# A change to a kernel

A Trainium2 kernel in Tile. Each change is traced through the code before it is run; then its result is given, and at the end why.

## The inputs

From the reference program:

~~~python
D_MODEL = 1024
BATCH = 1
SEQ = 1024
DEPTH = 2
GRID_W = 64
CTX_LEN = 256
Q_BLOCK = 128
ROPE_THETA = 10000.0
EPS = 1e-6
N_MOD = 6
MLA_HEADS = 8
MLA_NOPE = 64
MLA_ROPE = 32
MLA_V = 64
MLA_Q_RANK = 384
MLA_KV_RANK = 256
POOL_WINDOWS = (2, 4, 8, 16)
POOL_WIDTH = 512
POOL_GROUP = POOL_WIDTH // len(POOL_WINDOWS)
MIX0_IN = MLA_Q_RANK + MLA_KV_RANK + MLA_ROPE + POOL_WIDTH
MIX0_OUT = MLA_HEADS * MLA_V + POOL_WIDTH
GQA_HEADS = 8
GQA_KV_HEADS = 2
GQA_HEAD_DIM = 128
GQA_GROUP = GQA_HEADS // GQA_KV_HEADS
GQA_Q_W = GQA_HEADS * GQA_HEAD_DIM
GQA_KV_W = GQA_KV_HEADS * GQA_HEAD_DIM
D_FF = 2816
CONV_W = 3
N_EVEN = (DEPTH + 1) // 2
N_ODD = DEPTH // 2
kernel_name = 'hybrid_mla_pool_gqa_convffn_dit'
_drawn_inputs = setup_inputs
def setup_inputs(seed: int = 0) -> dict:
    key = jax.random.key(seed)
    ks = iter(jax.random.split(key, 32))
    D = D_MODEL
    def normal(shape, scale=1.0):
        return jax.random.normal(next(ks), shape, jnp.float32) * scale
    def gain(shape):
        return 1.0 + 0.05 * normal(shape)
    return {
        'x': normal((BATCH, SEQ, D)),
        'c': normal((BATCH, D)),
        'ctx': normal((BATCH, CTX_LEN, D)),
        'c_ctx': normal((D,)),
        'w_mod': normal((DEPTH, D, N_MOD * D), D ** -0.5),
        'b_mod': normal((DEPTH, N_MOD * D), 0.02),
        'mix0_w_in': normal((N_EVEN, D, MIX0_IN), D ** -0.5),
        'mla_g_q': gain((N_EVEN, MLA_Q_RANK)),
        'mla_w_uq': normal((N_EVEN, MLA_Q_RANK, MLA_HEADS * (MLA_NOPE + MLA_ROPE)), MLA_Q_RANK ** -0.5),
        'mla_g_kv': gain((N_EVEN, MLA_KV_RANK)),
        'mla_w_uk': normal((N_EVEN, MLA_KV_RANK, MLA_HEADS * MLA_NOPE), MLA_KV_RANK ** -0.5),
        'mla_w_uv': normal((N_EVEN, MLA_KV_RANK, MLA_HEADS * MLA_V), MLA_KV_RANK ** -0.5),
        'pool_w': normal((N_EVEN, len(POOL_WINDOWS), POOL_GROUP, POOL_GROUP), POOL_GROUP ** -0.5),
        'pool_scale': gain((N_EVEN, POOL_WIDTH)),
        'mix0_w_out': normal((N_EVEN, MIX0_OUT, D), MIX0_OUT ** -0.5),
        'gqa_w_in': normal((N_ODD, D, GQA_Q_W + 2 * GQA_KV_W), D ** -0.5),
        'gqa_g_q': gain((N_ODD, GQA_HEAD_DIM)),
        'gqa_g_k': gain((N_ODD, GQA_HEAD_DIM)),
        'gqa_w_out': normal((N_ODD, GQA_Q_W, D), GQA_Q_W ** -0.5),
        'ffn_w_up': normal((DEPTH, D, 2 * D_FF), D ** -0.5),
        'ffn_conv_w': normal((DEPTH, CONV_W, D_FF), CONV_W ** -0.5),
        'ffn_conv_b': normal((DEPTH, D_FF), 0.02),
        'ffn_w_down': normal((DEPTH, D_FF, D), D_FF ** -0.5),
        'g_final': gain((D,)),
    }
def setup_inputs(seed=0):
    import zlib
    import numpy as np
    out = dict(_drawn_inputs(seed))
    spreads = {}
    factors = {'ctx': 3.414,
     'mla_g_q': 8.0,
     'mla_g_kv': 5.288,
     'gqa_g_q': 8.0,
     'gqa_g_k': 8.0,
     'ffn_conv_b': 5.111}
    for name, (base, spread) in spreads.items():
        noise = np.random.default_rng([zlib.crc32(name.encode()), seed]).standard_normal(out[name].shape)
        drawn = base * np.exp(spread * noise) if base else spread * noise
        out[name] = __import__('jax').numpy.asarray(drawn.astype(out[name].dtype))
    for name, factor in factors.items():
        out[name] = (out[name] * factor).astype(out[name].dtype)
    return out
~~~

## The kernel

This version passes the check below. Parts that the changes do not touch are left out, as marked.

~~~python
from itertools import cycle, repeat
import numpy as np
import concourse.bass as bass
import concourse.tile as tile
from concourse import mybir
F32 = mybir.dt.float32
F32R = mybir.dt.float32r
BF16 = mybir.dt.bfloat16
AF = mybir.ActivationFunctionType
ALU = mybir.AluOpType
AX = mybir.AxisListType
PSUM = bass.MemoryType.PSUM
D = 1024
NLAT = 1024
NCTX = 256
T = NLAT + NCTX
# ... lines 17 to 22 left out
LATE = 2
# ... lines 24 to 27 left out
ENGINES = {mybir.EngineType.PE, mybir.EngineType.DVE, mybir.EngineType.Activation, mybir.EngineType.Pool}
CH = {0: (0, 512), 1: (512, 512), 2: (1024, 256)}
# ... lines 30 to 32 left out
def f32(ap):
    return ap.bitcast(F32)
def backbone(tc, a):
    nc = tc.nc
    V, S, P, PE, dma = nc.vector, nc.scalar, nc.gpsimd, nc.tensor, nc.sync
    live = []
    def pool(name, bufs, side, space=None):
        kw = {} if space is None else {"space": space}
        if space is None:
# ... lines 42 to 49 left out
    def mm3(out, pairs, first=True, last=True):
        n = 3 * len(pairs)
        i = 0
        for (wh, wl), (xh, xl) in pairs:
            for w, x in ((wh, xh), (wh, xl), (wl, xh)):
                PE.matmul(out, w, x, start=first and i == 0, stop=last and i == n - 1)
                i += 1
    cpool, _ = pool("const", 1, "left")
    ident = cpool.tile([128, 128], F32, name="ident")
    cols = cpool.tile([128, NCOL], F32, name="cols")
# ... lines 60 to 64 left out
    mods = [cpool.tile([128, 48, 2], F32, name=f"mod{l}") for l in (0, 1)]
    mod = {(l, w): mods[l][:, :, w] for l in (0, 1) for w in (0, 1)}
    V.memset(f32(ones), 1.0)
    V.memset(f32(sel), 0.0)
    V.memset(f32(sel[:, 112:128]), 1.0)
    V.memset(epst, EPS)
    wpool, _ = pool("w", 1, "left")
    def wload(src, n=1024, p=None, tag="w", bufs=2, halves=True):
# ... lines 73 to 79 stand in the diff
                return hi, lo
            def low(eng=V):
                eng.tensor_sub(lo[:, :n], raw[:, :n], f32(hi[:, :n]))
                return hi, lo
            if act:
                S.copy(hi[:, :n], raw[:, :n])
            else:
                P.tensor_scalar(out=hi[:, :n], in0=raw[:, :n], scalar1=1.0, scalar2=0.0, op0=ALU.mult, op1=ALU.add)
            return low if later else low()
        return split
    def small_split(hi, lo, src, n):
        def high(c):
            P.tensor_scalar(out=hi[:, c], in0=src[:, c], scalar1=1.0, scalar2=0.0, op0=ALU.mult, op1=ALU.add)
        def low(c):
            P.tensor_sub(lo[:, c], src[:, c], f32(hi[:, c]))
        return [lambda f=f, c=slice(o, min(o + 256, n)): f(c) for o in range(0, n, 256) for f in (high, low)]
# ... lines 96 to 99 left out
    class Tmp:
# ... lines 101 to 104 left out
        def __call__(self, tag, n, dt=F32):
# ... lines 106 to 108 left out
            if tag in self.turn:
                p = self.turn[tag].pop(0)
                self.turn[tag].append(p)
                bufs = bufs if p is self.p else 1
# ... lines 113 to 116 left out
    def newton(v, ss, n, width, tmp, dst):
        S.activation(v, ss, AF.Identity, scale=1.0 / width, bias=epst[:, 0:1])
        ln = tmp("y", n)
        S.activation(ln, v, AF.Ln)
        S.activation(dst, ln, AF.Exp, scale=-0.5)
        def rest():
            V.tensor_mul(ln, dst, dst)
            V.scalar_tensor_tensor(out=v, in0=ln, scalar=-0.5, in1=v, op0=ALU.mult, op1=ALU.mult)
            V.scalar_tensor_tensor(out=dst, in0=v, scalar=1.5, in1=dst, op0=ALU.add, op1=ALU.mult)
        return rest
    def add_squares(xs, n, tmp, eng=None, acc=None):
        for j, x in enumerate(xs):
            if acc is None:
                acc = tmp("x", n)
                S.activation(acc, x, AF.Square)
            else:
                sq = tmp("y", n)
                S.activation(sq, x, AF.Square)
                (eng or (V if j >= len(xs) - 2 else P)).tensor_add(acc, acc, sq)
        return acc
    def squares(xs, n, tmp, eng=None, acc=None):
        acc = add_squares(xs, n, tmp, eng, acc)
        hi, lo = tmp.pair(n)
        S.copy(hi, acc)
        V.tensor_sub(lo, acc, f32(hi))
        return acc, hi, lo
    def total(sq, n, psb):
        _, hi, lo = sq
        bank = psb("ss")[:, :n]
        PE.matmul(bank, ones, hi, start=True, stop=False)
        PE.matmul(bank, ones, lo, start=False, stop=True)
        return bank
    def rms_of(sq, n, width, tmp, psb, dst):
        newton(sq[0], total(sq, n, psb), n, width, tmp, dst)()
    def rms(xs, n, width, tmp, psb, dst):
        rms_of(squares(xs, n, tmp), n, width, tmp, psb, dst)
    def norm(xs, n, tmp, psb):
        r = tmp("r", n)
        rms(xs, n, D, tmp, psb, r)
        return r
    def modulate(xs, r, n, m, first, tmp, dsts):
        for k, (x, dst) in enumerate(zip(xs, dsts)):
            for f in modulate1(k, x, r, n, m, first, tmp, dst):
                f()
    def modulate1(k, x, r, n, m, first, tmp, dst, pool=True, tag=None):
        even = k % 2 == 0 or not pool
        hi, lo = dst
# ... lines 164 to 166 left out
        def scale():
            t.append(tmp(tag or ("y" if even else "z"), n))
            if even:
                V.scalar_tensor_tensor(out=t[0], in0=x, scalar=sc, in1=r, op0=ALU.mult, op1=ALU.mult)
            else:
                P.tensor_mul(t[0], x, r)
                P.tensor_scalar(out=t[0], in0=t[0], scalar1=sc, scalar2=sh, op0=ALU.mult, op1=ALU.add)
        def high():
            if even:
                S.activation(hi, t[0], AF.Identity, bias=sh)
            else:
                S.copy(hi, t[0])
        def low():
            if even:
                V.scalar_tensor_tensor(out=lo, in0=t[0], scalar=sh, in1=f32(hi), op0=ALU.add, op1=ALU.subtract)
            else:
                V.tensor_sub(lo, t[0], f32(hi))
        return scale, high, low
    rowp, _ = pool("row", 1, "left")
# ... lines 186 to 195 left out
    def load_silc(tile_of):
        sil = []
        for w in (0, 1):
            sil.append(tile_of(f"silc{w}"))
            dma.dma_start(sil[w], d_sil[w].partition_broadcast(128))
        return sil
    def mod_load(l, n, k, wm=None):
        if wm is None:
            wm = wpool.tile([128, D], F32, name="wm", tag="raw", bufs=2)
        dma.dma_start(wm, a["wmod"][l, n * 8 + k])
        return wm
    def mod_cols(l, n, k, whos, wm=None, spare="y"):
        i = n * 8 + k
        wm = wm or mod_load(l, n, k)
        for j, w in enumerate(whos):
# ... lines 211 to 214 left out
            V.tensor_tensor_reduce(
                out=out, in0=wm, in1=silc[w], op0=ALU.mult, op1=ALU.add,
                scale=1.0, scalar=bmod[:, l, i : i + 1], accum_out=mod[l, w][:, i : i + 1],
            )
            if n in (1, 4):
                P.tensor_scalar(out=mod[l, w][:, i : i + 1], in0=mod[l, w][:, i : i + 1], scalar1=1.0, scalar2=1.0, op0=ALU.mult, op1=ALU.add)
    cqp, close_cqp = pool("cqp", 1, "left")
    raws, low = {}, {}
    def low_tile(dt):
        return cqp.tile([128, 512], dt, name="low", tag="low", bufs=25)
    def raw_of(mt, c):
        c0, n = CH[c]
        if mt > 6:
            if (mt, "row") not in raws:
                raws[mt, "row"] = row(1, name="raw")
            return raws[mt, "row"][:, c0 : c0 + n]
        if (mt, c) not in raws:
# ... lines 232 to 236 left out
    def low_of(mts, c):
        if c < 2:
            for mt in mts:
                low[mt, c] = low_tile(F32R), low_tile(F32R)
        else:
            t = [low_tile(F32R).rearrange("p (i n) -> p i n", i=2) for _ in mts]
            low[mts[0], c], low[mts[1], c] = (t[0][:, 0], t[1][:, 0]), (t[0][:, 1], t[1][:, 1])
            if len(mts) > 2:
                low[mts[2], c] = t[2][:, 0], t[2][:, 1]
        return [low[mt, c] for mt in mts]
    hp, close_hp = pool("h0", 1, "left")
    def alloc_h(p, c, bufs):
        n = CH[c][1]
        if n == 512:
            return [tuple(p.tile([128, 512], F32R, name="h", tag="h", bufs=bufs) for _ in "hl") for _ in range(8)]
        res = []
        for _ in range(4):
            t = [p.tile([128, 2, 256], F32R, name="h", tag="h", bufs=bufs) for _ in "hl"]
# ... lines 255 to 258 left out
        return ps.tile([128, 512], F32, name=name, tag="b", bufs=8)
    xp, close_xp = pool("xin", 1, "right")
    tmp = Tmp(xp, x=2, y=2, z=2, hi=2, lo=2, r=2, mrow=1)
    xin, H = {}, {}
    win = {}
    order = [4, 5, 6, 7, 8, 9, 3, 2, 1, 0]
    def getw(i, **kw):
        if i < len(order) and order[i] not in win:
# ... lines 267 to 273 stand in the diff
            prow = prows[mt] = row(0, name="prow")
            V.memset(prow[:, 0:PADL], 0.0)
            V.memset(prow[:, PADL + NLAT : PADC], 0.0)
            V.memset(prow[:, PADC + NCTX : PADW], 0.0)
        c0, n = CH[c]
        if mt < 4:
            o = PADL + c0 if c < 2 else PADC
            S.copy(prows[mt][:, o : o + n], b)
# ... lines 282 to 290 stand in the diff
        evac(mt, c, mm_part(mt, c))
    def load_x(c):
        c0, n = CH[c]
        xin[c] = []
        for k in range(8):
            if k % 2 == 0:
                if c == 2:
                    t2 = xp.tile([128, 512], F32, name="xin", tag="xin", bufs=4)
                    dma.dma_start(t2, a["xc"][:, k : k + 2, :])
                elif c == 0 or k < 4:
                    t2 = row(k // 2 % 2, name="xin")
            if c == 1 and k > 3:
                xin[c].append(hp.tile([128, 512], F32, name="xin", tag="h", bufs=40))
                dma.dma_start(xin[c][k], a["xl"][k, :, c0 : c0 + n])
                continue
            t = t2[:, k % 2 * n : k % 2 * n + n]
            if c < 2:
                dma.dma_start(t, a["xl"][k, :, c0 : c0 + n])
            xin[c].append(t)
    def load_mod(n, half):
        res = []
        for k in range(8):
            res.append(hp.tile([128, 512], F32, name="wn", tag="h", bufs=40))
            dma.dma_start(res[-1], a["wmodn"][n, half, k])
        return res
    def mod_rows(ws):
        b = psb("mod")[:2]
        for k in range(8):
            PE.matmul(b, scol[:, k, :], ws[k], start=k == 0, stop=k == 7)
        t = tmp("mrow", 512)[:2]
        S.copy(t, b)
        return t
    def mod_turn(n, half, t, one):
        b = psb("turn")
        for m in range(4):
            PE.transpose(b[:, 2 * m : 2 * m + 2], t[:, m * 128 : m * 128 + 128], ident[:2, :2])
# ... lines 327 to 330 left out
    def scaled(c, r):
        for x in xin[c]:
            V.tensor_mul(x, x, r)
    def shifted(c, ks):
        n, m = CH[c][1], mod[0, c // 2]
        if c not in H:
            H[c] = alloc_h(hp, c, 40)
        for k in ks:
            x, (hi, lo) = xin[c][k], H[c][k]
            sh, sc = m[:, k : k + 1], m[:, 8 + k : 9 + k]
            t = tmp("z", n)
            S.activation(hi, x, AF.Identity, scale=sc, bias=sh)
            P.tensor_scalar(out=t, in0=x, scalar1=sc, scalar2=sh, op0=ALU.mult, op1=ALU.add)
# ... lines 344 to 348 left out
    dma.dma_start(scol, a["ccol"])
    srow = wpool.tile([128, 1024], F32, name="srow", tag="raw", bufs=2)[:2]
    dma.dma_start(srow, a["cvec"])
# ... lines 352 to 356 left out
    dma.dma_start(ident, a["ident"])
    dma.dma_start(bmod, a["bmod"])
    g10 = load_mod(1, 0)
    dma.dma_start(d_sil, srow)
# ... lines 361 to 367 left out
    scaled(0, r)
# ... lines 369 to 372 left out
    split(4)
    split(5)
# ... lines 375 to 377 left out
    for t, nm in ((cols, "cols"), (convw, "convw")):
        dma.dma_start(t, a[nm])
    def parts(mts, c, ks, banks):
        for k in ks:
            for mt in mts:
                if mt not in banks:
                    banks[mt] = psb()[:, : CH[c][1]]
                mm3(banks[mt], [(wk(win[mt], k), H[c][k])], first=k == 0, last=k == 7)
        if ks[-1] == 7:
            for mt in mts:
                evac(mt, c, banks[mt])
    t0 = mod_rows(g01)
    bk = {}
    parts((4, 5), 0, range(4), bk)
    mod_turn(0, 1, t0, 0.0)
    split(6)
# ... lines 394 to 399 left out
    parts((6,), 0, range(4), bk)
# ... lines 401 to 405 left out
    parts((4, 5, 6), 0, range(4, 6), bk)
    ss1 = total(sq1, 512, psb)
    scaled(2, r2)
    rest1 = newton(sq1[0], ss1, 512, D, tmp, r1)
    parts((4, 5, 6), 0, range(6, 8), bk)
# ... lines 411 to 413 left out
    scaled(1, r1)
    shifted(1, range(8))
    parts((4, 5, 6), 2, range(8), {})
    parts((4, 5, 6), 1, range(8), {})
# ... lines 418 to 421 left out
    tmp = Tmp(tp, x=3, y=2, hi=2, lo=2, r=1)
    edge = tp.tile([128, 4, 16], F32, name="edge")
    dma.dma_start(edge, a["edge"])
    rt = tp.tile([128, 2, NLAT], F32, name="rt")
    dma.dma_start(rt, a["rt"])
    d_qr = tc.dram_tile([4, 128, T], F32, name="d_qr")
    d_kr = tc.dram_tile([2, 32, T], F32, name="d_kr")
    d_po = tc.dram_tile([4, 2, 128, T], F32, name="d_po")
    jobs = [(0, n, k) for n in (2, 3) for k in range(8)]
    ph = tp.tile([128, 512], F32R, name="ph")
    pl = tp.tile([128, 512], F32R, name="pl")
    class LowRank:
        def __init__(self, mts, width, gcol, c):
            self.mts, self.width, self.gcol, self.c, self.n = mts, width, gcol, c, CH[c][1]
            self.xs = [raw_of(mt, c) for mt in mts]
            self.sq = squares(self.xs, self.n, tmp, V)
        def sum(self):
            self.ss = total(self.sq, self.n, psb)
# ... lines 440 to 453 stand in the diff
            cs, sn = rt[:rows, 0, c0 : c0 + n], rt[:rows, 1, c0 : c0 + n]
            res = []
            for x, y, op in ((e, o, ALU.subtract), (o, e, ALU.add)):
                r, r2 = tmp("x", n)[:rows], tmp("y", n)[:rows]
                V.tensor_mul(r, x, cs)
                V.tensor_mul(r2, y, sn)
                eng.tensor_tensor(out=r, in0=r, in1=r2, op=op)
                res.append(r)
        else:
            res = [e, o]
        def rest():
            ps = [[t[:rows] for t in tmp.pair(n)] for _ in res]
            for r, (hi, _) in zip(res, ps):
                S.copy(hi, r)
            for i, (r, (hi, lo)) in enumerate(zip(res, ps)):
                V.tensor_sub(lo, r, f32(hi))
                dma.dma_start(dst(i, 0), f32(hi[:keep]))
                dma.dma_start(dst(i, 1), f32(lo[:keep]))
        return rest
    class PoolOut:
        def __init__(self, g):
            self.g, self.x, self.b = g, {}, {}
        def parts(self, c):
            o = PADL + CH[c][0] if c < 2 else PADC
            x = prows[self.g][:, o : o + CH[c][1]]
            hi, lo = self.x[c] = tmp.pair(CH[c][1]) if c < 2 else (tmp("x", CH[c][1], F32R), tmp("y", CH[c][1], F32R))
            S.copy(hi, x)
            V.tensor_sub(lo, x, f32(hi))
        def product(self, c):
            self.b[c] = psb()[:, : CH[c][1]]
            mm3(self.b[c], [(wk((ph, pl), self.g), self.x[c])])
        def out(self, c):
            c0, n = CH[c]
            sc = cols[:, PSC + self.g : PSC + self.g + 1]
            hi, lo = tmp("x", n, F32R), tmp("y", n, F32R)
            S.activation(hi, self.b[c], AF.Identity, scale=sc)
            V.scalar_tensor_tensor(out=lo, in0=self.b[c], scalar=sc, in1=f32(hi), op0=ALU.mult, op1=ALU.subtract)
            dma.dma_start(d_po[self.g, 0, :, c0 : c0 + n], f32(hi))
            dma.dma_start(d_po[self.g, 1, :, c0 : c0 + n], f32(lo))
    wqk = {}
    def qk(j, bank):
        res = []
        for x, (src, k0, nk) in enumerate(((Q, 0, 3), (KV, 3, 2))):
            for c in (2, 0, 1):
                def piece(x=x, src=src, k0=k0, nk=nk, c=c):
                    c0, n = CH[c]
                    b = bank()[:, :n]
                    mm3(b, [(wk(wqk[j], k0 + k), low[src[k], c]) for k in range(nk)])
                    parts = []
# ... lines 503 to 518 stand in the diff
        prow = prows[mt]
        wd = WINDOWS[mt]
        cur, step = prow, 1
        while step < wd:
            h0 = 1 if step == 1 else step // 2
            nxt = row(1, name="psum")
            if step == 1:
                P.tensor_add(nxt[:, 1:PADW], prow[:, 0 : PADW - 1], prow[:, 1:PADW])
# ... lines 527 to 531 left out
        def rest():
            for s0, n in ((PADL, NLAT), (PADC, NCTX)):
                V.tensor_mul(cur[:, s0 : s0 + 8], cur[:, s0 : s0 + 8], edge[:, mt, 0:8])
                V.tensor_mul(cur[:, s0 + n - 8 : s0 + n], cur[:, s0 + n - 8 : s0 + n], edge[:, mt, 8:16])
                V.scalar_tensor_tensor(
                    out=prow[:, s0 : s0 + n], in0=cur[:, s0 : s0 + n], scalar=1.0 / wd, in1=prow[:, s0 : s0 + n],
                    op0=ALU.mult, op1=ALU.subtract,
                )
        return rest
    def mod_stream(n):
        b = [psb("mod")[:2] for _ in (0, 1)]
        ws = {}
        def load(k):
            if k < 8:
                ws[k] = wpool.tile([128, 1024], F32, name="wn", tag="raw", bufs=2)
                dma.dma_start(ws[k], a["wmodg"][n, k])
        def step(k):
            for h in (0, 1):
                PE.matmul(b[h], scol[:, k, :], ws[k][:, h * 512 : h * 512 + 512], start=k == 0, stop=k == 7)
            load(k + 1)
        def end():
            ts = []
            for h in (0, 1):
                ts.append(tmp("y", 512)[:2])
                S.copy(ts[h], b[h])
            return lambda: [mod_turn(2 + n, h, t, 0.0) for h, t in enumerate(ts)]
# ... lines 558 to 561 left out
    def bg():
        if loaded:
            loaded.pop(0)()
        if jobs:
            j = jobs.pop(0)
            wm = mod_load(*j, tp.tile([128, D], F32, name="wm", tag="wm", bufs=1))
            loaded.append(lambda: mod_cols(*j, (0, 1), wm))
    in_order = tc.manual_schedule(engines=ENGINES)
    in_order.__enter__()
    getw(3)
    split(7)
# ... lines 573 to 717 stand in the diff
    po[2].out(1)
    bg()
    close_hp()
    kqp, close_kqp = pool("kq", 1, "left")
    heads = {i: [[kqp.tile([128, T], F32R, name=f"{x}{i}{z}") for z in "hl"] for x in "qk"] for i in (2, 0, 1)}
    for _, k in heads.values():
# ... lines 724 to 750 stand in the diff
    po[0].out(1)
    in_order.__exit__(None, None, None)
    close_tp()
    close_modp()
    ap, close_ap = pool("att0", 1, "right")
    vt = [ap.tile([128, 8, 128], F32R, name=f"v{t}") for t in range(10)]
    d_al = tc.dram_tile([3, 128, T], F32, name="d_al")
    class Attn:
        def __init__(self, p, psp, half, prob):
            self.p, self.ps, self.half, self.prob = p, psp, half, prob
            self.now, self.exps, self.early, self.units, self.late, self.fill = 0, [], [], [], [], []
        def bank(self, tag="S"):
            return self.ps.tile([128, 512], F32, name=tag, tag=tag, bufs={"S": 4, "T": 3}[tag])
        def slot(self, scores=None):
# ... lines 765 to 769 left out
            if self.exps and self.exps[0][0] < self.now:
                _, n, f = self.exps.pop(0)
                f()
                if n < 512 and self.exps and self.exps[0][0] < self.now and self.exps[0][1] < 512:
                    self.exps.pop(0)[2]()
            for f in todo:
                f()
            first = self.units.pop(0)[1]() if self.units and self.units[0][0]() else None
            if len(self.late) >= LATE or (first is None and self.late):
                self.late.pop(0)()
            if first:
                self.late.append(first)
            if self.fill:
                self.fill.pop(0)()
# ... lines 784 to 786 left out
        def stage(self, qat, kh, kl, q0, lat, sc, *weigh):
            plan = [[(0, 0)], [(0, 512)], [(0, 1024), (1, 1024)], [(1, 0)], [(1, 512)]] if lat else [[(0, 1024), (1, 1024)]]
            rows = [self.Row(self, i, 3 if lat else 1, *sc(i)) for i in (0, 1)]
            if not lat:
                pc = wpool.tile([128, 1024], F32, name="pc", tag="raw", bufs=2)
                for i in (0, 1):
                    rows[i].p = pc[:, i * NCTX : i * NCTX + NCTX]
            for pieces in plan:
                def scores(pieces=pieces):
                    t = self.bank()
                    todo = []
                    for n, (i, kc) in enumerate(pieces):
                        o = t if len(pieces) == 1 else t[:, n * 256 : n * 256 + 256]
                        qh, ql = qat(q0 + i * 128)
                        ks = slice(kc, kc + o.shape[-1])
                        PE.matmul(o, qh, kh[:, ks], start=True, stop=False)
                        PE.matmul(o, qh, kl[:, ks], start=False, stop=False)
                        PE.matmul(o, ql, kh[:, ks], start=False, stop=True)
# ... lines 805 to 808 left out
        class Row:
            def __init__(self, at, i, n, scale, neg):
                self.at, self.i, self.n, self.scale, self.neg = at, i, n, scale, neg
                self.parts, self.ready = [], None
                self.mx = at.p.tile([128, 4], F32, name="mx", tag="mx", bufs=8)
                self.sm = at.p.tile([128, 4], F32, name="sm", tag="sm", bufs=8)
                self.p = None
            def piece(self, s, kc):
                mx, n, at = self.mx, self.n, self.at
                j = len(self.parts)
                self.parts.append((s, kc))
# ... lines 820 to 824 left out
                if isinstance(self.neg, float):
                    V.tensor_scalar(out=mx[:, 3:4], in0=mx[:, 0:1], scalar1=self.neg, scalar2=0.0, op0=ALU.mult, op1=ALU.add)
                else:
                    V.tensor_mul(mx[:, 3:4], mx[:, 0:1], self.neg)
                parts = self.parts if self.i == 0 else sorted(self.parts, key=lambda x: x[0].shape[-1])
                for j, (s, kc) in enumerate(parts):
                    at.exps.append((at.now, s.shape[-1], lambda s=s, kc=kc, j=j: self.exp(s, kc, j)))
            def exp(self, s, kc, j):
                if self.p is None:
                    self.p = self.at.prob()
                o = self.p[:, kc : kc + s.shape[-1]] if self.n > 1 else self.p
                S.activation(o, s, AF.Exp, scale=self.scale, bias=self.mx[:, 3:4], accum_out=self.sm[:, j : j + 1])
                if j == self.n - 1:
                    self.at.early.append(self.normalise)
            def normalise(self):
# ... lines 840 to 843 left out
                P.tensor_scalar(out=self.p, in0=self.p, scalar1=sm[:, 3:4], scalar2=1.0, op0=ALU.mult, op1=ALU.mult)
                self.ready = self.at.now
        def weigh(self, rows, kts, pv, done):
# ... lines 847 to 850 left out
            for u in range(0, n, 2):
                def first(u=u):
# ... lines 853 to 860 left out
                    def second():
                        if u == 0:
                            out.append(self.ps.tile([128, 256], F32, name="pv", tag="pv", bufs=1))
                        for j in (0, 1):
# ... lines 865 to 867 left out
                            for x, (st, mv) in enumerate(ops):
                                PE.matmul(out[0], st, mv, start=(u + j == 0 and x == 0), stop=(u + j == n - 1 and x == len(ops) - 1))
# ... lines 870 to 873 left out
    def vpart(t, bank):
        t0 = t % 4 * 128
        b = bank()
        mm3(b, [(tuple(x[:, t0 : t0 + 128] for x in low[KV[k], t // 4]), tuple(x[:, k * 512 : k * 512 + 512] for x in wv)) for k in range(2)])
        b4 = b.rearrange("p (h d) -> p h d", d=64)
        his = [vt[t][:, par::2, par * 64 : par * 64 + 64] for par in (0, 1)]
        for par in (0, 1):
            S.copy(his[par], b4[:, par::2, :])
# ... lines 882 to 889 left out
    ring = [row(0, name="p")] + [row(1, name="p") for _ in (0, 1)] + [ap.tile([128, T], F32, name=f"p{i}") for i in (0, 1)]
    def prob():
        ring.append(ring.pop(0))
        return ring[-1][:, :T]
    HB = 40
    class Ring:
        def __init__(self):
            self.pools = [(cqp, "low", 25)]
# ... lines 898 to 900 left out
        def tile(self, shape, dt, name, tag, bufs):
            p, tag, n = self.pools[next(self.turn[name])]
            return p.tile(shape, dt, name=name, tag=tag, bufs=n)
    at = Attn(ap, psS, lambda name: ap.tile([128, 512], F32R, name=name, tag=name, bufs=LATE + 1), prob)
# ... lines 905 to 907 left out
    at.fill += [lambda t=t: vpart(t, lambda: at.bank("T")) for t in range(NV, 10)]
    A = {}
    def operand(c, k):
        hi, lo = A[c][k]
        src = f32(lo) if k < 3 else al[:, CH[c][0] : CH[c][0] + CH[c][1]]
        if k < 3:
            dma.dma_start(src, d_al[k, :, CH[c][0] : CH[c][0] + CH[c][1]])
        return small_split(hi, lo, src, CH[c][1])
    def operands(c):
        c0, n = CH[c]
        A[c] = alloc_h(hp, c, HB)
        for k in range(4, 8):
            for z, t in enumerate(A[c][k]):
                dma.dma_start(f32(t), d_po[k - 4, z, :, c0 : c0 + n])
        return [f for k in range(3) for f in operand(c, k)]
    class Out:
# ... lines 924 to 930 left out
        def split(self, i, act=False, **kw):
            if i < len(self.jobs):
                self.w[i] = self.w[i](act, **kw)
        def some(self, i, c, bank, u, n):
            if u == 0:
                self.b[i, c] = bank()[:, : CH[c][1]]
# ... lines 937 to 940 left out
        def update(self, i, c):
            x, m, mt = xs_of(c)[self.jobs[i][1]], mod[self.l, 1 if c == 2 else 0], self.jobs[i][1]
            V.scalar_tensor_tensor(out=x, in0=self.b[i, c], scalar=m[:, 16 + mt : 17 + mt], in1=x, op0=ALU.mult, op1=ALU.add)
    hp = Ring()
    out0 = Out(0, a["wout0"], ((0, 2), (1,)), A, (4, 5, 6, 7, 0, 1, 2, 3))
    for h in range(8):
        j, i = h // 2, h % 2
        if i == 0:
            if j < 3:
                wqk[j + 1] = wload(a["wqk"][j + 1], 640)
                at.fill += [lambda: None] * 4
                wqk[j + 1] = wqk[j + 1](small=at.fill)
            else:
                out0.load(0)
# ... lines 955 to 961 stand in the diff
        def pv(t, h=h):
            return (vt[t][:, h, :],)
        def done(q0, last, i=i, j=j):
            def f(out):
                d0, s0 = i * 64, 64 - i * 64
                t = ap.tile([128, 256], F32, name="vo", tag="vo", bufs=1)
                S.copy(t, out)
                o = al[d0 : d0 + 64, q0 : q0 + 256]
                P.tensor_scalar(out=o, in0=t[s0 : s0 + 64, :], scalar1=1.0, scalar2=0.0, op0=ALU.mult, op1=ALU.add)
                P.tensor_add(o, o, t[d0 : d0 + 64, :])
                if last and i == 1 and j < 3:
                    dma.dma_start(d_al[j], al[:, :T])
                    if j == 2:
                        at.fill += operands(0) + operands(2)
                if i == 1 and j == 3 and q0 in (256, 1024):
                    at.fill[:0] = [lambda fs=operand(q0 // 512, 3): [f() for f in fs]]
            return f
        ks = tuple(x[0:96, :] for x in heads[h % 3][1])
        def qat(q, h=h):
            return tuple(x[0:96, q : q + 128] for x in heads[h % 3][0])
        for q0 in (0, 256, 1024, 512, 768):
            if q0 == 1024:
                at.stage(qat, *ks, q0, False, lambda i: (SC0, -SC0), (8, 9), pv, done(q0, False))
            else:
                at.stage(qat, *ks, q0, True, lambda i: (SC0, -SC0), range(10), pv, done(q0, q0 == 768))
    at.fill[:0] = [lambda i=i, c=c, u=u: out0.some(i, c, at.bank, u, 2) for i in (0, 1) for c in (0, 2) for u in (0, 2, 4, 6)]
    at.flush()
    while at.fill:
        at.fill.pop(0)()
# ... lines 991 to 993 left out
    xlp, _ = pool("x", 1, "left")
    xl = [xlp.tile([128, NLAT], F32, name=f"x{k}") for k in range(8)]
    hp2, _ = pool("h", 1, "left")
    xcp, close_xcp = pool("xc", 1, "left")
    xc = xcp.tile([128, 2048], F32, name="xc", tag="xc").rearrange("p (k n) -> p k n", k=8)
    for k in range(8):
        dma.dma_start(xl[k], a["xl"][k])
        if k == 0:
            dma.dma_start(xc, a["xc"])
# ... lines 1003 to 1006 left out
    def xs_of(c):
        c0, n = CH[c]
        return [xc[:, k, :] if c == 2 else xl[k][:, c0 : c0 + n] for k in range(8)]
# ... lines 1010 to 1012 left out
    def project(ws, groups, ops, l, first, ks):
# ... lines 1014 to 1018 left out
        for i, (g, mt) in enumerate(jobs):
            for q, c in enumerate(groups[g]):
                n = CH[c][1]
# ... lines 1022 to 1027 left out
                V.scalar_tensor_tensor(out=x, in0=b, scalar=m[:, 16 + mt : 17 + mt], in1=x, op0=ALU.mult, op1=ALU.add)
            yield g, mt
    np_, close_n = pool("nx", 1, "right")
    tmp = Tmp(np_, x=3, y=2, z=1, hi=1, lo=1)
    H = {}
    KS = (0, 2, 1, 4, 3, 6, 5, 7)
    class Norm:
        def __init__(self, l, c, first):
            self.c, self.n, self.first, self.i, self.fresh, self.late = c, CH[c][1], first, 0, {}, []
            self.m = mod[l, 1 if c == 2 else 0]
        def add(self, eng=None, tile_of=None, lag=False):
# ... lines 1039 to 1043 left out
            else:
                sq = (tile_of or tmp)("y", self.n)
                S.activation(sq, x, AF.Square)
                self.late.append(lambda e=eng or (V if self.i > 5 else P): e.tensor_add(self.acc, self.acc, sq))
# ... lines 1048 to 1050 left out
        def flush(self):
            while self.late:
                self.late.pop()()
        def split(self):
            self.flush()
            self.sq = (self.acc,) + tmp.pair(self.n)
            S.copy(self.sq[1], self.acc)
            V.tensor_sub(self.sq[2], self.acc, f32(self.sq[1]))
# ... lines 1059 to 1091 left out
        H[c] = alloc_h(hp, c, HB)
# ... lines 1093 to 1100 left out
    def wload_halves(src):
        raw = wpool.tile([128, 1024], F32, name="raw", tag="raw", bufs=2)
        dma.dma_start(raw, src)
        hi, lo = Halves(), Halves()
# ... lines 1105 to 1189 left out
                start(gate, upper, conv, mix, lambda: down(f), load, up, mods, lambda: dp.tile([128, D], F32, name="wm", tag="dnh", bufs=2), load_ahead, ahead)
# ... lines 1191 to 1330 left out
        for _ in range(5 - EXTRA):
# ... lines 1332 to 1385 left out
            v = vp.tile([128, 512], F32R, name=f"v1{t}", tag={4: "hi", 5: "lo", 6: "y", 7: "z"}.get(t, f"v{t}"))
# ... lines 1387 to 1395 left out
    k1 = [[row(g, F32R, f"k1{g}{h}") for h in "hl"] for g in (0, 1)]
    qtiles = {}
    def q_of(h, c):
        c0, n = CH[c]
# ... lines 1400 to 1410 left out
    def rope1(b, c, gcol, dst, n):
        c0 = CH[c][0]
        t = tmp("y", n)
        V.scalar_tensor_tensor(out=t, in0=b, scalar=cols[:, gcol : gcol + 1], in1=rc[:, c0 : c0 + n], op0=ALU.mult, op1=ALU.mult)
# ... lines 1415 to 1421 left out
    win = {8: wx["k"]}
# ... lines 1423 to 1428 left out
    def split(eng=P):
        i = wnext.pop(0)
        win[i] = win[i](True, True)(eng)
        getw()
    def product(mt, c, ks=range(8), b=None):
        if b is None:
            b = psb("qk")[:, : CH[c][1]]
        mm3(b, [(wk(win[mt], k), H[c][k]) for k in ks], first=ks[0] == 0, last=ks[-1] == 7)
        return b
    class Key:
# ... lines 1439 to 1449 left out
        def rest(self):
            c0, n = CH[self.c]
            t = self.t
            self.newton()
            if self.c < 2:
                V.tensor_mul(t, t, self.r)
            else:
                V.scalar_tensor_tensor(out=t, in0=self.b, scalar=cols[:, G1K : G1K + 1], in1=self.r, op0=ALU.mult, op1=ALU.mult)
            S.copy(k1[self.g][0][:, c0 : c0 + n], t)
        def end(self):
            c0, n = CH[self.c]
# ... lines 1461 to 1463 left out
    class Query:
# ... lines 1465 to 1482 left out
        def rest(self):
            if self.h % 4 == 3:
                self.newton()
# ... lines 1486 to 1489 left out
    def values(ts, ks, banks, bank=lambda: psb("v")):
# ... lines 1491 to 1511 left out
        P.tensor_scalar(out=y, in0=x, scalar1=-1.0, scalar2=1.0, op0=ALU.mult, op1=ALU.mult)
# ... lines 1513 to 1516 left out
    pending, old, later, due = [], None, [], 0
    def splits():
        nonlocal due
        for _ in range(due):
# ... lines 1521 to 1524 left out
        mt, c, b = pending.pop(0)
# ... lines 1526 to 1548 left out
    for now, (mt, c) in enumerate(jobs):
# ... lines 1550 to 1574 left out
        hi, lo = q0s[c]
# ... lines 1576 to 1588 left out
    at = Attn(ap, psS, half, lambda: ap.tile([128, T], F32, name="p", tag="p", bufs=5))
# ... lines 1590 to 1592 left out
    def qsplit(h):
# ... lines 1594 to 1596 left out
        def low(c):
            V.tensor_sub(qs[h][1][:, c], q_of(h, c.start // 512), f32(qs[h][0][:, c]))
# ... lines 1599 to 1607 left out
        for q0 in (0, 256, 512, 768):
# ... lines 1609 to 1639 left out
    def start1(gate, upper, conv, mix, down, load, up, mods, wm_tile, load_ahead, ahead):
# ... lines 1641 to 1644 left out
        for i in range(8):
            o.product(i)
            o.split(i + 1, True)
# ... lines 1648 to 1650 left out
        n0.split()
# ... lines 1652 to 1658 left out
        n0.rest()
# ... lines 1660 to 1671 left out
        n1.split()
# ... lines 1673 to 1678 left out
        n1.rest()
# ... lines 1680 to 1693 left out
    tmp = Tmp(np_, x=3, y=2, z=1, hi=2, lo=2, r=2)
    def finish1(gate, upper, conv, mix, down, product, spare):
# ... lines 1696 to 1707 left out
        class Piece:
            def __init__(self, c0, n):
                self.c0, self.n, self.acc, self.b, self.sqs, self.scaled = c0, n, tmp("x", n), {}, {}, set()
                self.c, self.o = c0 // 512, c0 % 512
                self.xs = [x[:, c0 : c0 + n] for x in xl]
# ... lines 1713 to 1716 left out
            def sq(self, d):
                self.sqs[d] = self.acc if d == 0 else spare("sq", self.n) if d % 2 else tmp("y", self.n)
                S.activation(self.sqs[d], self.xs[d], AF.Square)
            def add(self, d, eng):
                eng.tensor_add(self.acc, self.acc, self.sqs[d])
            def hi(self):
                self.hl = tmp.pair(self.n)
                S.copy(self.hl[0], self.acc)
# ... lines 1725 to 1727 left out
                self.ss = total((None,) + self.hl, self.n, psb)
            def root(self):
                self.r = tmp("r", self.n)
                self.newton = newton(self.acc, self.ss, self.n, D, tmp, self.r)
            def rest(self):
                self.newton()
            def pre(self, k):
                S.activation(self.xs[k], self.xs[k], AF.Copy, scale=cols[:, GFIN + k : GFIN + k + 1])
# ... lines 1736 to 1745 stand in the diff
        p, q, t = Piece(0, 512), Piece(512, 256), Piece(768, 256)
        p.prod(0)
        p.upd(0)
        p.sq(0)
        p.prod(1)
        p.upd(1)
        p.sq(1)
# ... lines 1753 to 1795 left out
        p.rest()
# ... lines 1797 to 1833 left out
        q.rest()
# ... lines 1835 to 1964 left out
~~~

## The check

Each version is built for the chip and then run in the instruction-level simulator with its race detector on. The run must end, and the outputs must be finite and agree with the reference within bounds. A version can fail by a data race, a semaphore race, a deadlock, NaN or inf, wrong values, a read of memory that it has not written, or a refusal by the build. The simulator fills memory that was never written with NaN and refuses most reads of bytes that still belong to an earlier tile. Tile gives a tile its slot at its first write; tiles of one tag take their slots in the order in which the code first writes them, while other ready work may be reordered; a deadlock over slots is found when the kernel is built.

## Change 1, to the kernel above

~~~diff
--- before.py
+++ after.py
@@ -73,7 +73,13 @@
         p = p or wpool
         raw = wpool.tile([128, 1024], F32, name="raw", tag="raw", bufs=2)
         dma.dma_start(raw[:, :n], src)
-        def split(act=False, later=False, small=None):
+        def split(act=False, later=False, small=None, packed=False):
+            if packed:
+                w = p.tile([128, 1024], F32R, name="w", tag=tag + "h", bufs=bufs)
+                src3, w3 = (x.rearrange("p (k n) -> p k n", n=128) for x in (raw, w))
+                S.copy(w3[:, :, 0:64], src3[:, :, 0:64])
+                V.tensor_sub(w3[:, :, 64:128], src3[:, :, 0:64], f32(w3[:, :, 0:64]))
+                return w
             hi, lo = [p.tile([128, 1024], F32R, name=f"w{z}", tag=tag + z if halves else tag, bufs=bufs) for z in "hl"]
             if small is not None:
                 small += small_split(hi, lo, raw, n)
@@ -267,7 +273,7 @@
             win[order[i]] = wload(a["win0"][order[i]], **kw)
     def split(mt):
         if mt in win and callable(win[mt]):
-            win[mt] = win[mt](mt not in (4, 5, 6))
+            win[mt] = win[mt](mt not in (4, 5, 6), packed=mt == 9)
     prows = {}
     def evac(mt, c, b):
         if mt < 4 and mt not in prows:
@@ -282,9 +288,17 @@
         elif mt < 9:
             S.copy(raw_of(mt, c), b)
         else:
-            return rope_eo(b[0:32], b[32:64], c, lambda i, z: d_kr[z, 16 * i : 16 * i + 16, c0 : c0 + n], 32, 16)
+            t = tmp("hi", n)[:64]
+            S.copy(t, b[64:128])
+            V.tensor_add(t, t, b[0:64])
+            return rope_eo(t[0:32], t[32:64], c, lambda i, z: d_kr[z, 16 * i : 16 * i + 16, c0 : c0 + n], 32, 16)
     def mm_part(mt, c):
         b = psb()[:, : CH[c][1]]
+        if mt == 9:
+            for k in range(8):
+                for z, x in enumerate(H[c][k]):
+                    PE.matmul(b, win[mt][:, k * 128 : k * 128 + 128], x, start=k == z == 0, stop=k == 7 and z == 1)
+            return b
         mm3(b, [(wk(win[mt], k), H[c][k]) for k in range(8)])
         return b
     def part(mt, c):
@@ -440,14 +454,16 @@
         def root(self):
             self.r = tmp("r", self.n)
             self.rest = newton(self.sq[0], self.ss, self.n, self.width, tmp, self.r)
-        def apply(self):
-            self.rest()
-            parts = low_of(self.mts, self.c)
-            for i, (x, (hi, lo)) in enumerate(zip(self.xs, parts)):
-                V.scalar_tensor_tensor(out=x, in0=x, scalar=cols[:, self.gcol + i : self.gcol + i + 1], in1=self.r, op0=ALU.mult, op1=ALU.mult)
-                S.copy(hi, x)
-            for x, (hi, lo) in zip(self.xs, parts):
-                V.tensor_sub(lo, x, f32(hi))
+        def scale(self, i):
+            if i == 0:
+                self.rest()
+                self.parts = low_of(self.mts, self.c)
+            x = self.xs[i]
+            V.scalar_tensor_tensor(out=x, in0=x, scalar=cols[:, self.gcol + i : self.gcol + i + 1], in1=self.r, op0=ALU.mult, op1=ALU.mult)
+            S.copy(self.parts[i][0], x)
+        def low(self, i):
+            hi, lo = self.parts[i]
+            V.tensor_sub(lo, self.xs[i], f32(hi))
     def rope_eo(e, o, c, dst, rows, keep, eng=P):
         c0, n = CH[c]
         if c < 2:
@@ -503,16 +519,18 @@
                     for i in (0, 1):
                         hi, lo = [t[0:64, c0 : c0 + n] for t in heads[(2 * j + i) % 3][x]]
                         parts.append((b[i * 64 : i * 64 + 64, :], hi, lo))
-                    for r, hi, _ in parts:
-                        S.copy(hi, r)
-                    for r, hi, lo in parts:
-                        V.tensor_sub(lo, r, f32(hi))
-                    if x == 0 and c == 2:
-                        for i in (0, 1):
-                            h = 2 * j + i
-                            for z, t in enumerate(heads[h % 3][x]):
-                                dma.dma_start(f32(t[64:80, :]), d_qr[z, h * 16 : h * 16 + 16, :])
-                                dma.dma_start(f32(t[80:96, :]), d_qr[2 + z, h * 16 : h * 16 + 16, :])
+                    def rest():
+                        for r, hi, _ in parts:
+                            S.copy(hi, r)
+                        for r, hi, lo in parts:
+                            V.tensor_sub(lo, r, f32(hi))
+                        if x == 0 and c == 2:
+                            for i in (0, 1):
+                                h = 2 * j + i
+                                for z, t in enumerate(heads[h % 3][x]):
+                                    dma.dma_start(f32(t[64:80, :]), d_qr[z, h * 16 : h * 16 + 16, :])
+                                    dma.dma_start(f32(t[80:96, :]), d_qr[2 + z, h * 16 : h * 16 + 16, :])
+                    return rest
                 res.append(piece)
         return res
     def window(mt):
@@ -573,145 +591,182 @@
     getw(4)
     k0 = LowRank(KV, 256, GKV, 0)
     k2 = LowRank(KV, 256, GKV, 2)
-    part(7, 0)
+    b7_0 = mm_part(7, 0)
+    evac(7, 0, b7_0)
     split(8)
     getw(5)
-    b = mm_part(7, 2)
+    b7_2 = mm_part(7, 2)
     k0.sum()
     k2.sum()
     k0.root()
-    evac(7, 2, b)
+    evac(7, 2, b7_2)
     k1 = LowRank(KV, 256, GKV, 1)
-    b = mm_part(7, 1)
-    k0.apply()
+    b7_1 = mm_part(7, 1)
+    k0.scale(0)
+    k0.scale(1)
+    k0.low(0)
+    k0.low(1)
     k2.root()
     bg()
-    k2.apply()
-    evac(7, 1, b)
+    k2.scale(0)
+    k2.scale(1)
+    k2.low(0)
+    k2.low(1)
+    evac(7, 1, b7_1)
     praw = wpool.tile([128, 1024], F32, name="raw", tag="raw", bufs=2)
     dma.dma_start(praw[:, :512], a["pw"])
-    part(8, 0)
+    b8_0 = mm_part(8, 0)
+    evac(8, 0, b8_0)
     k1.sum()
     k1.root()
     split(9)
     q0 = LowRank(Q, 384, GQ, 0)
-    part(8, 2)
-    k1.apply()
+    b8_2 = mm_part(8, 2)
+    evac(8, 2, b8_2)
+    k1.scale(0)
+    k1.scale(1)
+    k1.low(0)
+    k1.low(1)
     q2 = LowRank(Q, 384, GQ, 2)
-    b = mm_part(8, 1)
+    b8_1 = mm_part(8, 1)
     getw(6)
-    evac(8, 1, b)
+    evac(8, 1, b8_1)
     S.copy(ph, praw[:, :512])
     V.tensor_sub(pl, praw[:, :512], f32(ph))
-    b0 = mm_part(9, 0)
+    b9_0 = mm_part(9, 0)
     q0.sum()
     q2.sum()
     q0.root()
     q1 = LowRank(Q, 384, GQ, 1)
     split(3)
-    b2 = mm_part(9, 2)
-    q0.apply()
+    b9_2 = mm_part(9, 2)
+    q0.scale(0)
+    q0.scale(1)
+    q0.scale(2)
+    q0.low(0)
+    q0.low(1)
+    q0.low(2)
     q2.root()
     getw(7)
-    b1 = mm_part(9, 1)
-    q2.apply()
+    b9_1 = mm_part(9, 1)
+    q2.scale(0)
+    q2.scale(1)
+    q2.scale(2)
+    q2.low(0)
+    q2.low(1)
+    q2.low(2)
     q1.sum()
     q1.root()
-    f0 = evac(9, 0, b0)
+    f0 = evac(9, 0, b9_0)
     stream = mod_stream(0)
     def steps(n=1):
         for _ in range(n):
             stream.pop(0)()
-    fs = {}
+    es, fs = {}, {}
     def eo(c):
         c0, n = CH[c]
         xs = [low[mt, c] for mt in Q]
         e, o = psb()[:, :n], psb()[:, :n]
         mm3(e, [(wk(weo, k), xs[k]) for k in range(3)])
         mm3(o, [(wk(weo, 3 + k), xs[k]) for k in range(3)])
-        fs[c] = rope_eo(e, o, c, lambda i, z: d_qr[2 * i + z, :, c0 : c0 + n], 128, 128, V)
+        es[c] = e, o
+    def ro(c):
+        c0, n = CH[c]
+        fs[c] = rope_eo(*es[c], c, lambda i, z: d_qr[2 * i + z, :, c0 : c0 + n], 128, 128, V)
     po = {g: PoolOut(g) for g in range(4)}
-    b = mm_part(3, 0)
-    q1.apply()
-    f2 = evac(9, 2, b2)
+    b3_0 = mm_part(3, 0)
+    q1.scale(0)
+    q1.scale(1)
+    q1.scale(2)
+    q1.low(0)
+    q1.low(1)
+    q1.low(2)
+    f2 = evac(9, 2, b9_2)
     f0()
     split(2)
-    evac(3, 0, b)
-    b = mm_part(3, 2)
+    evac(3, 0, b3_0)
+    b3_2 = mm_part(3, 2)
     steps()
     f2()
-    f1 = evac(9, 1, b1)
-    evac(3, 2, b)
-    b = mm_part(3, 1)
+    f1 = evac(9, 1, b9_1)
+    evac(3, 2, b3_2)
+    b3_1 = mm_part(3, 1)
     f1()
-    evac(3, 1, b)
+    evac(3, 1, b3_1)
     w3 = window(3)
     steps()
     weo = wload(a["weo"], 768)
     bg()
     bg()
-    part(2, 0)
+    b2_0 = mm_part(2, 0)
+    evac(2, 0, b2_0)
     steps()
     weo = weo(True)
     bg()
-    part(2, 2)
+    b2_2 = mm_part(2, 2)
+    evac(2, 2, b2_2)
     steps()
-    part(2, 1)
+    b2_1 = mm_part(2, 1)
+    evac(2, 1, b2_1)
     getw(8)
     w3()
     w2 = window(2)
     steps()
     eo(0)
+    ro(0)
     split(1)
     bg()
     eo(2)
+    ro(2)
     fs[0]()
     steps()
     po[3].parts(0)
     eo(1)
+    ro(1)
     fs[2]()
     steps()
     fs[1]()
     po[3].parts(2)
     getw(9)
-    b = mm_part(1, 0)
+    b1_0 = mm_part(1, 0)
     po[3].parts(1)
     bg()
-    evac(1, 0, b)
+    evac(1, 0, b1_0)
     steps()
-    b = mm_part(1, 2)
+    b1_2 = mm_part(1, 2)
     po[3].product(0)
     po[3].product(2)
-    evac(1, 2, b)
+    evac(1, 2, b1_2)
     split(0)
     turn = stream.pop(0)()
-    b = mm_part(1, 1)
+    b1_1 = mm_part(1, 1)
     w2()
     po[3].product(1)
     po[3].out(0)
     po[3].out(2)
     wqk[0] = wload(a["wqk"][0], 640)
-    evac(1, 1, b)
+    evac(1, 1, b1_1)
     w1 = window(1)
     turn()
-    for c in (0, 2, 1):
-        po[2].parts(c)
-    b = mm_part(0, 0)
+    po[2].parts(0)
+    po[2].parts(2)
+    po[2].parts(1)
+    b0_0 = mm_part(0, 0)
     po[3].out(1)
-    evac(0, 0, b)
+    evac(0, 0, b0_0)
     bg()
-    b = mm_part(0, 2)
+    b0_2 = mm_part(0, 2)
     po[2].product(0)
     po[2].product(2)
-    evac(0, 2, b)
+    evac(0, 2, b0_2)
     wqk[0] = wqk[0](True)
     wv = wload(a["wuv"])
     po[2].out(0)
     po[2].out(2)
-    b = mm_part(0, 1)
+    b0_1 = mm_part(0, 1)
     po[2].product(1)
     w1()
-    evac(0, 1, b)
+    evac(0, 1, b0_1)
     w0 = window(0)
     po[1].parts(0)
     po[1].parts(2)
@@ -724,27 +779,33 @@
         for z in (0, 1):
             dma.dma_start(f32(k[z][64:96, :]), d_kr[z])
     fill = qk(0, psb)
-    fill.pop(0)()
+    g0 = fill.pop(0)()
+    g0()
     po[1].parts(1)
-    fill.pop(0)()
+    g1 = fill.pop(0)()
+    g1()
     wv = wv(True)
     po[1].product(0)
     po[1].product(2)
-    fill.pop(0)()
+    g2 = fill.pop(0)()
+    g2()
     w0()
     po[1].product(1)
     po[1].out(0)
     po[1].out(2)
-    fill.pop(0)()
+    g3 = fill.pop(0)()
+    g3()
     po[0].parts(0)
     po[0].parts(2)
     po[1].out(1)
-    fill.pop(0)()
+    g4 = fill.pop(0)()
+    g4()
     bg()
     po[0].parts(1)
     po[0].product(0)
     po[0].product(2)
-    fill.pop(0)()
+    g5 = fill.pop(0)()
+    g5()
     po[0].out(0)
     po[0].product(1)
     po[0].out(2)
@@ -955,7 +1016,7 @@
                 at.fill += [lambda: None] * 4
                 out0.split(0, small=at.fill)
         elif j < 3:
-            at.fill += qk(j + 1, lambda: at.bank("T"))
+            at.fill += [lambda f=f: f()() for f in qk(j + 1, lambda: at.bank("T"))]
         else:
             out0.load(1)
             out0.split(1, small=at.fill)
@@ -1736,10 +1797,10 @@
                 self.scaled.add(k)
             def out(self, k, eng):
                 x = self.xs[k]
-                if eng is P:
-                    if k not in self.scaled:
-                        self.pre(k)
-                    P.tensor_mul(x, x, self.r)
+                if eng is P and k not in self.scaled:
+                    self.pre(k)
+                if k in self.scaled:
+                    eng.tensor_mul(x, x, self.r)
                 else:
                     V.scalar_tensor_tensor(out=x, in0=x, scalar=cols[:, GFIN + k : GFIN + k + 1], in1=self.r, op0=ALU.mult, op1=ALU.mult)
                 dma.dma_start(a["y"][k, :, self.c0 : self.c0 + self.n], x)
~~~

### Trace

1. The hunks, in order.
 - `wload.split` gains `packed`: one F32R tile on tag `wh`, columns 0:64 of each 128-block = high part, 64:128 = low part. No `wl` tile.
 - The outer `split(mt)` passes `packed=mt == 9`.
 - `evac` for mt 9: a new SBUF temporary `t` (tag `hi`, 64 partitions) is fed by S and V, and goes to `rope_eo` instead of PSUM slices.
 - `mm_part` for mt 9: 16 matmuls into one bank.
 - `LowRank.apply` is split into `scale(i)` and `low(i)`.
 - `qk.piece` returns a closure `rest`.
 - Main sequence: renamed banks, expanded calls, `eo` split into `eo` and `ro`, and `fill.pop(0)()` followed by the returned call.
 - Attention fill: `f()()` wrapper.
 - `Piece.out`: the branch is chosen by membership in `scaled`.

2. Packed weights. `S.copy(w3[:, :, 0:64], src3[:, :, 0:64])` and then `V.tensor_sub(w3[:, :, 64:128], src3[:, :, 0:64], f32(w3[:, :, 0:64]))`. With `n`=1024, the DMA into `raw[:, :n]` fills 8 blocks of 128, so every column read has been written. Both writes together fill all 1024 columns of `w`. Both V inputs start at partition 0. The function returns before the ordinary `hi, lo` tiles are made, so those names are not needed.

3. Does the packed product give the same number? At k=0, z=0: `start=k == z == 0` is true. At k=0, z=1 the chain is `0 == 1`, false. At k=4 both trips accumulate. At k=7, z=1 `stop` is true. Bank rows 0:64 hold Wh·(xh+xl) and rows 64:128 hold Wl·(xh+xl). Their sum holds the old three terms plus Wl·xl, which is more exact. The stationary slice is 128 columns, so all 128 rows of the bank are written. Nothing is wrong in the arithmetic.

4. The new evacuation. `t = tmp("hi", n)[:64]`; `S.copy(t, b[64:128])` reads PSUM partitions 64..127 and writes SBUF 0..63. That is one input and a shifted output, and every partition set comes from dim 0. `V.tensor_add(t, t, b[0:64])` has one SBUF input at 0 and one PSUM input at 0, within the limit of one PSUM tensor input. Rows 0:32 are e and 32:64 are o.

5. What does `rope_eo(t[0:32], t[32:64], ...)` do with these, with `rows`=32? For c=0, `cs, sn = rt[:rows, 0, ...], rt[:rows, 1, ...]`, SBUF tiles starting at partition 0. The loop's first trip has x=e, y=o:
 - `V.tensor_mul(r, x, cs)`: x = `t[0:32]`, SBUF start 0; cs start 0. Same start.
 - `V.tensor_mul(r2, y, sn)`: y = `t[32:64]`, SBUF start 32; sn = `rt[0:32]`, SBUF start 0. Both inputs are in SBUF and their start partitions are 32 and 0, different quadrants.
 The second trip has x=o: `V.tensor_mul(r, x, cs)` has starts 32 and 0 again. Before the change x and y were `b[32:64]` in PSUM, so only one SBUF input existed and the pair did not arise.

6. Is that operand pair allowed? The Trainium skill's VectorE page says that the compiler back end compares the start partitions of the SBUF inputs of `tensor_tensor` and refuses the instruction with NCC_IBIR297 when they differ. Tile's extra waiting deals only with the chip hang that such a pair can cause; it does not make the starts equal. `tensor_mul` is a `tensor_tensor`. The kernel's own `done` shows the constraint being respected: it first moves `t[s0 : s0 + 64, :]` into `o` with a one-input `P.tensor_scalar`, and then adds `t[d0 : d0 + 64, :]`, at the same start as `o`.

7. The c=2 case has no rope, so `res = [e, o]`. In `rest`, `ps` slices `t[:rows]` from fresh pairs, start 0. `V.tensor_sub(lo, r, f32(hi))` for i=1 has r = `t[32:64]` at 32 and hi at 0: a second instance of the same mismatch, both in SBUF. The only uses of mt 9 are c = 0, 2, 1, and each has such an instruction.

8. Does holding `t` in a two-slot `hi` tag also deadlock? The order is `f2 = evac(9, 2, b9_2)`, then `f0()`, then `f2()`. With `t` of c=2 in one slot, `f0` writes its first hi in the other. Its second hi needs a slot; `t` is freed only by `f2`. The first hi, however, is freed by its own `V.tensor_sub(lo, ...)` and DMA. V's queue reaches that subtraction with the already written hi and r as its inputs, and the DMA's issuer is not in `ENGINES`. S can stand at the second copy until then. `f2` repeats this with `t` still held: its first hi is again freed by V and the DMA before the second is written. No cycle on the printed lines, only a loss of overlap. `Tmp`'s body is partly left out.

9. `LowRank`: `scale(0)` runs `self.rest()` and makes `self.parts` before any `low(i)`. Every call site runs scale 0.. in order, then the lows: KV has 2, Q has 3. Same instruction order as before.

10. `piece`: the closure captures `parts`, `x`, `c`, `j`, local to each call or argument. The six `fill.pop(0)()` calls each have their `g` invoked at once. In attention, `f()()` with `f=f` bound runs both halves. The DMAs from `d_qr` keep their place. `eo(c)` stores `es[c]` and `ro(c)` follows at once, so each `fs[c]` exists before its own `fs[c]()`. The rename of `b` does not alter bank lifetimes.

11. `Piece.out`: on P with k absent, `pre(k)` runs and (by `self.scaled.add(k)`) membership holds, so P multiplies. On V with k absent, the fused form stays; with k present, a plain multiply avoids a second gain. Both inputs start at partition 0.

12. Weighing. The arithmetic, tags and closures hold. The pair in steps 5 and 7 is unconditional and is met when the kernel is built, before any simulated instruction. The forecast is a refusal by the build over VectorE inputs at SBUF partitions 32 and 0. The remaining doubt is whether the build used applies that comparison.

Verdict before the run: the build refuses it (chance of passing: 7 in 100).

### Result

The version passed the check.

## Why change 1 passed

A near version deadlocked:

~~~text
DeadlockException: Deadlock detected!
Tile wm_1449 (needed by I-1450, InstDMACopy from kernel.py::211) is waiting for a slot of tag 'wm' (without tag= or offset=, a tile's tag is its name) of pool 'ta' (bufs=1); all of that tag's slots are held by wm_982.
Tile x_1263 (needed by I-1265, InstTensorTensor from kernel.py::474) is waiting for a slot of tag 'x' (without tag= or offset=, a tile's tag is its name) of pool 'ta' (bufs=3); all of that tag's slots are held by x_1157, x_1255, x_1258.
[cut]
~~~

From that version to this one:

~~~diff
--- before.py
+++ after.py
@@ -289,5 +289,5 @@
             S.copy(raw_of(mt, c), b)
         else:
-            t = tmp("x", n)[:64]
+            t = tmp("hi", n)[:64]
             S.copy(t, b[64:128])
             V.tensor_add(t, t, b[0:64])
~~~

The tightest place is the `x` tag of `tmp = Tmp(tp, x=3, y=2, hi=2, lo=2, r=1)` at `f0 = evac(9, 0, b9_0)`. One `x` tile is the sum of squares of `q1`: `q1.root()` has been issued, but `self.rest()` still reads it, and that runs in `q1.scale(0)`, after `f0`. `rope_eo` writes two more as `r`. That makes three of three.

The near version took `t` from `x` too: a fourth. The message has x_1263 waiting for x_1157, x_1255 and x_1258, at kernel.py::474, which by the diff's line numbers is `V.tensor_mul(r, x, cs)` in `rope_eo`: the second `r`, held up by the sum, `t` and the first `r`. The second trip still reads `t`, the first `r` waits for `f0()`, and the sum waits for V work queued behind the stuck multiply. The wm_1449 wait is likely the same stop, since `mod_cols` also runs on V. The three slots and their holders are in the message; why none of them is freed is read from the order of the code.

`t = tmp("hi", n)[:64]` leaves `x` at three. The earlier `hi` tiles have their readers issued by then. For c=2, `t` stays until `f2()`, but in `f0()` and `f2()` the first high part is freed by `V.tensor_sub(lo, r, f32(hi))` and its DMA, so the second gets that slot.

On a chip. No chip run of this version is shown, and a pass in the simulator leaves that open.

The trace in hindsight. Step 6 went wrong, and the forecast in 12 leans on it; steps 5 and 7 read the start partitions correctly. `V.tensor_mul(r2, y, sn)` does have SBUF inputs starting at 32 and 0, but step 6 assumed that this build applies the refusal NCC_IBIR297 which the Trainium skill's VectorE page gives. The check's build accepted the pair, so it did not apply that refusal. Step 6 itself named the sign against it: Tile adds waits for exactly such pairs, which presupposes that they can be built. Its appeal to `done` shows a Pool instruction, no evidence about VectorE. Whether the production compiler would take the pair is not run, and the pass does not settle it.

Step 8 closes the `hi` tag correctly, but no step counted the `x` tag at `evac(9, 0, b9_0)`. The printed `x=3`, the pending `q1` rest and the two `r` tiles show it full, which is why the choice of tag for `t` decides. The checks of the packed product, the closures and `Piece.out` hold.

To carry over. When a new temporary enters a helper under a manual schedule, count the live tiles of its tag at that call, including a sum that a deferred Newton step still reads. Treat a documented compiler refusal as a risk to weigh, not as proof that this builder applies it.
